# A change to a kernel

A Trainium2 kernel in Tile for eight cores. Each change is traced through the code before it is run; then its result is given, and at the end why.

## The inputs

From the reference program:

~~~python
D_MODEL = 1024
BATCH = 1
SEQ = 256
DEPTH = 2
HEAD_DIM = 64
N_HEADS = D_MODEL // HEAD_DIM
H_DIL = (N_HEADS * 3) // 8
H_FOX = (N_HEADS - H_DIL) // 2
H_SB = N_HEADS - H_DIL - H_FOX
DIL_PATTERNS = ((128, 1), (512, 4), (2048, 16))
BLOCK = 128
D_FF = ((8 * D_MODEL // 3 + 127) // 128) * 128
N_EXPERTS = 8
TOP_K = 2
N_DENSE = (DEPTH + 1) // 2
N_MOE = DEPTH // 2
PROJ_OUT = 3 * D_MODEL + H_FOX
EPS = 1e-6
NEG = -1e30
kernel_name = "hybrid_dilated_fox_stickbreaking_moe_block"
_drawn_inputs = setup_float32
def setup_float32(seed: int = 0) -> dict:
    key = jax.random.key(0)
    ks = jax.random.split(key, 16)
    f32 = jnp.float32
    sd = D_MODEL ** -0.5
    sf = D_FF ** -0.5
    return {
        "x": jax.random.normal(ks[0], (BATCH, SEQ, D_MODEL), f32),
        "mix_norm": 1.0 + 0.05 * jax.random.normal(ks[1], (DEPTH, D_MODEL), f32),
        "w_in": sd * jax.random.normal(ks[2], (DEPTH, D_MODEL, PROJ_OUT), f32),
        "forget_bias": 1.0 + 0.5 * jax.random.normal(ks[3], (DEPTH, H_FOX), f32),
        "head_norm": 1.0 + 0.05 * jax.random.normal(ks[4], (DEPTH, D_MODEL), f32),
        "w_out": sd * jax.random.normal(ks[5], (DEPTH, D_MODEL, D_MODEL), f32),
        "ffn_norm": 1.0 + 0.05 * jax.random.normal(ks[6], (DEPTH, D_MODEL), f32),
        "dense_w_gate": sd * jax.random.normal(ks[7], (N_DENSE, D_MODEL, D_FF), f32),
        "dense_w_up": sd * jax.random.normal(ks[8], (N_DENSE, D_MODEL, D_FF), f32),
        "dense_w_down": sf * jax.random.normal(ks[9], (N_DENSE, D_FF, D_MODEL), f32),
        "router_w": sd * jax.random.normal(ks[10], (N_MOE, D_MODEL, N_EXPERTS), f32),
        "moe_w_gate": sd * jax.random.normal(ks[11], (N_MOE, N_EXPERTS, D_MODEL, D_FF), f32),
        "moe_w_up": sd * jax.random.normal(ks[12], (N_MOE, N_EXPERTS, D_MODEL, D_FF), f32),
        "moe_w_down": sf * jax.random.normal(ks[13], (N_MOE, N_EXPERTS, D_FF, D_MODEL), f32),
        "final_norm": 1.0 + 0.05 * jax.random.normal(ks[14], (D_MODEL,), f32),
    }
def setup_float32(seed=0):
    import zlib
    import numpy as np
    out = dict(_drawn_inputs(seed))
    spreads = {}
    factors = {}
    for name, (base, spread) in spreads.items():
        noise = np.random.default_rng([zlib.crc32(name.encode()), seed]).standard_normal(out[name].shape)
        drawn = base * np.exp(spread * noise) if base else spread * noise
        out[name] = __import__('jax').numpy.asarray(drawn.astype(out[name].dtype))
    for name, factor in factors.items():
        out[name] = (out[name] * factor).astype(out[name].dtype)
    return out
def setup_inputs():
    return {k: jnp.asarray(v).astype(jnp.bfloat16) for k, v in setup_float32(0).items()}
~~~

## The kernel

This version passes the check below.

~~~python
import numpy as np
import ml_dtypes
import concourse.bass as bass
from concourse import mybir
BF = mybir.dt.bfloat16
F32 = mybir.dt.float32
FH = mybir.dt.float16
DI = mybir.DependencyInfo(mybir.DependencyClass.Sync, mybir.DependencyReason.DATA)
ACT = mybir.ActivationFunctionType
ALU = mybir.AluOpType
AX = mybir.AxisListType
CORES = ("core_a", "core_b", "hbm")
G8 = [list(range(8))]
EPS = 1e-6
NEG = -1e30
CAP = 128
NBLK = 22
SLOT_B = [8 + (c + 3) % 8 for c in range(8)]
def input_shard_spec():
    return {
        "w_out": (None, None, CORES),
        "dense_w_gate": (None, None, CORES),
        "dense_w_up": (None, None, CORES),
        "dense_w_down": (None, None, CORES),
        "moe_w_gate": (None, CORES, None, None),
        "moe_w_up": (None, CORES, None, None),
        "moe_w_down": (None, CORES, None, None),
    }
def _tables():
    q = np.arange(256)[:, None]
    k = np.arange(256)[None, :]
    d = q - k
    mult = ((d >= 0) & (d <= 128)).astype(np.float64)
    mult += (d >= 0) & (d % 4 == 0)
    mult += (d >= 0) & (d % 16 == 0)
    dil = np.where(mult > 0, np.log(np.maximum(mult, 1.0)), NEG).astype(np.float32)
    causal = np.where(d >= 0, 0.0, NEG).astype(np.float32)
    strict = np.where(d > 0, 0.0, NEG).astype(np.float32)
    def bf(m):
        return m.astype(ml_dtypes.bfloat16)
    masks = np.zeros((8, 128, 640), ml_dtypes.bfloat16)
    cst = np.zeros((8, 128, 32), np.float32)
    for c in range(8):
        sb = 1.0 if c < 5 else 0.0
        a = dil if c < 6 else causal
        a = np.concatenate([a[:128, :128], a[128:, :128]], axis=1)
        hi = bf(a)
        masks[c, :, 0:128] = bf((strict if c < 5 else causal)[:128, :128])
        masks[c, :, 128:384] = hi
        masks[c, :, 384:640] = bf(np.where(a > -1e29, a - hi.astype(np.float32), 0.0))
        cst[c, :, 0] = np.log(np.expm1(2.0 ** (-8.0 * (c + 1) / 6))) if c < 6 else 0.0
        cst[c, :, 1] = -1e4 if c < 5 else 0.0
        cst[c, 64:, 2] = sb * EPS ** 0.5
        cst[c, :, 3] = 1.0 - sb
        cst[c, :, 4] = -sb
        cst[c, :, 8 + c] = 1.0
        if c >= 6:
            cst[c, :, 16 + c - 6] = -1.0
        if c >= 5:
            cst[c, :, 21 + 2 + c - 5] = -1.0
    kk = np.arange(128)[:, None]
    kf = np.arange(128)[None, :]
    uu = np.zeros((128, 384), ml_dtypes.bfloat16)
    uu[:, 0:128] = np.eye(128)
    uu[:, 128:256] = kk <= kf
    uu[:, 256:384] = np.arange(1, 129)[None, :]
    return masks, cst, uu
class InOrder:
    def __init__(self, tc, eng):
        self._tc, self._eng = tc, eng
    def __getattr__(self, name):
        f = getattr(self._eng, name)
        def call(*a, **k):
            r = f(*a, **k)
            if hasattr(r, "ins"):
                self._tc.keep_in_program_order(r)
            return r
        return call
def kernel(tc, ins, outs):
    nc = tc.nc
    V, S, T, SP = (InOrder(tc, e) for e in (nc.vector, nc.scalar, nc.tensor, nc.sync))
    P = nc.gpsimd
    masks_np, cst_np, uu_np = _tables()
    masks_d = nc.inline_tensor(masks_np, name="attn_masks")
    cst_d = nc.inline_tensor(cst_np, name="core_consts")
    uu_d = nc.inline_tensor(uu_np, name="tri_consts")
    pid = nc.sync.partition_id()
    x = ins["x"]
    w_in = ins["w_in"]
    with tc.sbuf_pool(name="wt", bufs=1) as W, tc.sbuf_pool(name="act", bufs=1) as A, \
            tc.sbuf_pool(name="tmp", bufs=2) as B, tc.psum_pool(name="ps", bufs=1) as PS:
        def bank(i, shape, dtype=F32, name=None):
            return PS.tile(shape, dtype, tag=f"bank{i}", name=name or f"bank{i}")
        def after(d, anchor):
            if anchor is not None:
                tc.add_manual_dep(d.ins, anchor.ins.name, DI, reason="pace")
            return d
        xin = A.tile([128, 2, 1024], BF, name="xin", tag="g0")
        cold = W.tile([128, 256], BF, name="cold")
        V.memset(cold[:], 0.0)
        pcold = bank(7, [128, 256])
        for _ in range(10):
            T.matmul(pcold[:], cold[:, 0:128], cold[:], start=True, stop=True)
        uu = W.tile([128, 640], BF, name="uu")
        S.dma_start(out=uu[:, 0:128], in_=uu_d[:, 0:128])
        S.dma_start(out=xin[:, 1, :], in_=x[0, 128:256, :])
        wf = [W.tile([128, 8, 5], BF, name=f"wf{l}") for l in range(2)]
        S.preload_act_table_set("natural_log_exp_and_others")
        SP.dma_start(out=xin[:, 0, :], in_=x[0, 0:128, :])
        ident, U0, U1 = uu[:, 0:128], uu[:, 128:384], uu[:, 128:256]
        iota1, blk = uu[:, 384:512], uu[:, 512:640]
        onescol = uu[:, 256:257]
        offA = pid * 64
        offB = 512 + ((pid + 3) % 8) * 64
        wq, wk, wv, wo = [], [], [], []
        for l in range(2):
            wqk = W.tile([128, 2, 8, 128], BF, name=f"wqk{l}", tag=f"wqk{l}")
            wq.append(wqk[:, 0])
            wk.append(wqk[:, 1])
            wv.append(W.tile([128, 8, 128], BF, name=f"wv{l}"))
            wo.append(W.tile([128, 8, 128], BF, name=f"wo{l}"))
        cst = W.tile([128, 32], F32, name="cst")
        masks = W.tile([128, 1152], BF, name="masks")
        gv8 = W.tile([8, 128], BF, name="gv8")
        hng = W.tile([128, 2], BF, name="hng")
        def win_loads(l):
            src = w_in[l].rearrange("(k p) e -> p k e", p=128)
            return [(dst[:, :, 64 * s_:64 * s_ + 64], src[:, :, bass.ds(off + j * 1024, 64)])
                    for j, dst in ((2, wv[l]), (1, wk[l]), (0, wq[l])) for s_, off in ((0, offA), (1, offB))]
        def load_wf(l, anchor=None):
            src = w_in[l].rearrange("(k p) e -> p k e", p=128)
            after(SP.dma_start(out=wf[l][:], in_=src[:, :, 3072:3077]), anchor)
        def load_wo(l, anchor=None):
            src = ins["w_out"][l].rearrange("(h p) m -> p h m", p=64)
            after(SP.dma_start(out=wo[l][0:64, :, :], in_=src[:, 0:8, :]), anchor)
            after(SP.dma_start(out=wo[l][64:128, 0:5, :], in_=src[:, 11:16, :]), anchor)
            after(SP.dma_start(out=wo[l][64:128, 5:8, :], in_=src[:, 8:11, :]), anchor)
        SP.dma_start(out=gv8[:], in_=ins["mix_norm"][0].rearrange("(k p) -> k p", p=128))
        for n_, (o_, i_) in enumerate(win_loads(0)):
            SP.dma_start(out=o_, in_=i_)
            if n_ == 1:
                load_wf(0)
        pidg = P.partition_id()
        offAg = pidg * 64
        offBg = 512 + ((pidg + 3) % 8) * 64
        P.dma_start(out=cst[:], in_=cst_d[bass.ds(pidg, 1), :, :].rearrange("a p f -> (a p) f"))
        fb = W.tile([128, 2, 5], BF, name="fb")
        P.dma_start(out=fb[:], in_=ins["forget_bias"][:, :].partition_broadcast(128))
        msrc = masks_d[bass.ds(pid, 1), :, :].rearrange("a p f -> (a p) f")
        SP.dma_start(out=masks[:, 128:768], in_=msrc)
        SP.dma_start(out=uu[:, 128:256], in_=uu_d[:, 128:256])
        SP.dma_start(out=iota1, in_=uu_d[:, 256:384])
        gown = W.tile([128, 4], BF, name="gown")
        for l in range(2):
            P.dma_start(out=hng[0:64, l:l + 1], in_=ins["head_norm"][l, bass.ds(offAg, 64)].rearrange("(p o) -> p o", o=1))
            P.dma_start(out=hng[64:128, l:l + 1], in_=ins["head_norm"][l, bass.ds(offBg, 64)].rearrange("(p o) -> p o", o=1))
        for j, (nm, l) in enumerate((("mix_norm", 1), ("ffn_norm", 0), ("ffn_norm", 1))):
            P.dma_start(out=gown[:, j:j + 1], in_=ins[nm][l, bass.ds(pidg * 128, 128)].rearrange("(p o) -> p o", o=1))
        load_wo(0)
        wg0 = W.tile([128, 8, 352], BF, name="wg0", tag="wg0")
        wu0 = W.tile([128, 8, 352], BF, name="wu0", tag="wu0")
        wd0 = W.tile([128, 8, 3, 128], BF, name="wd0", tag="wd0")
        SP.dma_start(out=wg0[:], in_=ins["dense_w_gate"][0].rearrange("(k p) f -> p k f", p=128))
        SP.dma_start(out=wu0[:], in_=ins["dense_w_up"][0].rearrange("(k p) f -> p k f", p=128))
        dsrc = ins["dense_w_down"][0].rearrange("(c r) m -> c r m", r=352)
        SP.dma_start(out=wd0[:, :, 0:2, :], in_=dsrc[:, 0:256, :].rearrange("c (p j) m -> p c j m", j=2))
        rwb = W.tile([128, 8], BF, name="rwb")
        P.dma_start(out=rwb[:], in_=ins["router_w"][0, bass.ds(pidg * 128, 128), :])
        gfin = W.tile([128, 128], BF, name="gfin")
        P.dma_start(out=gfin[:], in_=ins["final_norm"][bass.ds(pidg * 128, 128)].partition_broadcast(128))
        wge = W.tile([128, 8, 2816], BF, name="wge")
        wue = W.tile([128, 8, 2816], BF, name="wue")
        wde_tags = [f"wde{i}" for i in range(7)] + ["wqk0", "wg0", "wu0", "wd0"]
        wde = []
        sg = ins["moe_w_gate"][0, 0].rearrange("(k p) f -> p k f", p=128)
        su = ins["moe_w_up"][0, 0].rearrange("(k p) f -> p k f", p=128)
        sd = ins["moe_w_down"][0, 0].rearrange("(b p) m -> p b m", p=128)
        chunks = []
        for g in range(6):
            f0, f1 = g * 512, min(2816, g * 512 + 512)
            for kh in range(2):
                chunks.append((wge[:, 4 * kh:4 * kh + 4, f0:f1], sg[:, 4 * kh:4 * kh + 4, f0:f1]))
            for kh in range(2):
                chunks.append((wue[:, 4 * kh:4 * kh + 4, f0:f1], su[:, 4 * kh:4 * kh + 4, f0:f1]))
            for b in range(4 * g, min(22, 4 * g + 4), 2):
                chunks.append((b, sd[:, b:b + 2, :]))
        def prefetch(n, anchor=None):
            while n > 0 and chunks:
                dst, src, *half = chunks.pop(0)
                if isinstance(dst, int):
                    wd_t = W.tile([128, 2, 1024], BF, name=f"wde_t{dst // 2}", tag=wde_tags[dst // 2])
                    wde.append(wd_t)
                    dst = wd_t[:]
                if n == 0.5 and not half:
                    m = dst.shape[1] // 2
                    chunks.insert(0, (dst[:, m:], src[:, m:], True))
                    dst, src, half = dst[:, 0:m], src[:, 0:m], [True]
                n -= 0.5 if half else 1
                after(SP.dma_start(out=dst, in_=src), anchor)
        class Exchange:
            def __init__(self, outs_, sems):
                self.cm = tc.collective(replica_groups=G8, shared_outs=[o[:] for o in outs_], sems=sems)
                self.cc, self.n, self.incs = self.cm.__enter__(), 0, []
            def gather(self, out, in_, pat, **kw):
                sem = self.cc.sems[self.n]
                self.n += 1
                k = dict(rearrange=pat) if kw.get("a2a") else dict(repeat=pat)
                inc = self.cc.remote_dma_broadcast_einops(out, in_, remote_sem=sem, **k)
                self.incs.append((sem, inc))
            def wait(self, *tiles):
                for (sem, inc), t_ in zip(self.incs, tiles):
                    self.cc.wait_inc(sem, inc, acquire=[t_[:]])
                self.incs = []
            def close(self):
                self.cm.__exit__(None, None, None)
        prefetch(1)
        ones = W.tile([128, 256], F32, name="ones")
        V.memset(ones[:], 1.0)
        V.memset(uu[:, 256:384], 1.0)
        V.memset(blk, 0.0)
        for h_ in range(2):
            V.memset(uu[64 * h_:64 * h_ + 64, 512 + 64 * h_:576 + 64 * h_], 1.0 / 64)
        V.memset(masks[:, 0:128], 0.0)
        V.memset(masks[:, 1024:1088], 1.0)
        P.tensor_scalar(masks[:, 1088:1152], ones[:, 0:64], cst[:, 3:4], None, op0=ALU.mult)
        P.tensor_scalar(masks[:, 768:896], ones[:, 0:128], cst[:, 4:5], None, op0=ALU.mult)
        P.tensor_scalar(masks[:, 896:1024], masks[:, 128:256], 0.0, None, op0=ALU.is_equal)
        P.tensor_tensor(masks[:, 896:1024], masks[:, 896:1024], ident, op=ALU.add)
        P.tensor_scalar(masks[:, 896:1024], masks[:, 896:1024], cst[:, 4:5], None, op0=ALU.mult)
        eps_t = W.tile([128, 1], F32, name="eps_t")
        V.memset(eps_t[:], EPS)
        identf = W.tile([128, 128], F32, name="identf")
        identh = W.tile([128, 128], FH, name="identh")
        g32 = W.tile([128, 8], F32, name="g32")
        gown32 = W.tile([128, 3], F32, name="gown32")
        hng32 = W.tile([128, 2], F32, name="hng32")
        wsel = [W.tile([128, 8, 2], BF, name=f"wsel{l}") for l in range(2)]
        wf_s = [W.tile([128, 8, 2], F32, name=f"wfs{l}") for l in range(2)]
        fbs = [W.tile([128, 2], F32, name=f"fbs{l}") for l in range(2)]
        def forget_cols(l):
            for j in range(2):
                sel = cst[:, 16 + 5 * j:21 + 5 * j]
                t5 = B.tile([128, 8, 5], F32, tag="t5", name="t5")
                V.tensor_tensor(t5[:], wf[l][:], sel.unsqueeze(1).to_broadcast([128, 8, 5]), op=ALU.mult)
                V.tensor_reduce(wf_s[l][:, :, j], t5[:], axis=AX.X, op=ALU.add)
                t6 = B.tile([128, 5], F32, tag="t6", name="t6")
                V.tensor_tensor(t6[:], fb[:, l, :], sel, op=ALU.mult)
                V.tensor_reduce(fbs[l][:, j:j + 1], t6[:], axis=AX.X, op=ALU.add)
            V.tensor_tensor(fbs[l][:], fbs[l][:], cst[:, 0:2], op=ALU.add)
            V.tensor_copy(wsel[l][:], wf_s[l][:])
        def warm(n, b=7, src=None):
            ps = bank(b, [128, 512])
            for _ in range(n):
                T.matmul(ps[:], ident, uu[:, 0:512] if src is None else src, start=True, stop=True)
        def rstd(out, ss, scale):
            tmp = B.tile([128, 8], F32, tag="rs", name="rs")
            n = ss.shape[-1]
            S.activation(tmp[:, 0:n], ss, ACT.Ln, bias=eps_t[:], scale=scale)
            S.activation(out, tmp[:, 0:n], ACT.Exp, scale=-0.5)
        def bcast_r(r_tok, ps, name):
            for t in range(2):
                T.matmul(ps[:, t * 128:(t + 1) * 128], r_tok[:, t:t + 1].to_broadcast([128, 128]), identf[:],
                         start=True, stop=True)
            R = A.tile([128, 256], F32, name=name, tag="R")
            V.tensor_copy(R[:], ps[:, 0:256])
            return R
        ss0 = A.tile([128, 2], F32, name="ss0")
        junk = A.tile([128, 1024], BF, name="junk", tag="k2")
        for t in range(2):
            S.activation(junk[:], xin[:, t, :], ACT.Square, accum_out=ss0[:, t:t + 1])
        r0 = A.tile([128, 2], F32, name="r0")
        rstd(r0[:], ss0[:], 1.0 / 1024)
        ghT = A.tile([128, 8, 256], FH, name="ghT0", tag="g1")
        V.tensor_copy(identf[:], ident)
        V.tensor_copy(identh[:], ident)
        pts = [bank(i, [128, 2, 256], BF) for i in range(4)]
        pgt = bank(4, [128, 8], BF)
        for t in range(2):
            for k in range(8):
                T.transpose(pts[k // 2][:, k % 2, t * 128:(t + 1) * 128], xin[:, t, k * 128:(k + 1) * 128], ident)
            if t == 0:
                T.transpose(pgt[:], gv8[:], ident[0:8, 0:8])
        V.tensor_copy(g32[:], pgt[:])
        hT = A.tile([128, 256], F32, name="hT_x", tag="hA")
        for k in range(8):
            V.tensor_scalar(ghT[:, k, :], pts[k // 2][:, k % 2, :], g32[:, k:k + 1], None, op0=ALU.mult)
        pxo = bank(5, [128, 256], BF)
        pidt = nc.tensor.partition_id()
        for t in range(2):
            T.transpose(pxo[:, t * 128:(t + 1) * 128], xin[:, t, bass.ds(pidt * 128, 128)], ident)
        S.copy(hT[:], pxo[:])
        warm(2, 7, xin[:, 1, 0:512])
        mB0, mB1 = masks[:, 128:256], masks[:, 0:128]
        mA, mL = masks[:, 256:512], masks[:, 512:768]
        def mask_t(ps, m0, m1, first):
            for b, m_ in enumerate((m0, m1, m0)):
                T.matmul(ps[:, b * 128:(b + 1) * 128], m_, ident, start=(first and b == 0), stop=False)
        def mask_z():
            zT = bank(4, [128, 384])
            mask_t(zT, mB0, mB1, True)
            return zT
        def mask_rest():
            sA, sB, zF, aT = (bank(i, [128, 384]) for i in (2, 3, 5, 6))
            for m_ in (mA, mL):
                T.matmul(sA[:, 0:256], ident, m_, start=(m_ is mA), stop=False)
                T.matmul(sA[:, 256:384], ident, m_[:, 0:128], start=False, stop=False)
            T.matmul(sB[:, 128:384], ident, masks[:, 0:256], start=True, stop=False)
            T.matmul(sB[:, 0:128], ident, mB0, start=False, stop=False)
            mask_t(zF, mB0, mB1, True)
            for m_ in (mA, mL):
                mask_t(aT, m_[:, 0:128], m_[:, 128:256], m_ is mA)
            return sA, sB, zF, aT
        def gh_bufs(name):
            return (A.tile([128, 8, 256], FH, name=f"ghT_{name}", tag=("g0" if name == "f0" else "g4")),
                    A.tile([128, 8, 2], F32, name=f"ssa_{name}"))
        def attention(l, ghT, r_tok, hcur):
            if l == 1:
                zT = mask_z()
                sA, sB, zF, aT = mask_rest()
            pv = bank(1, [128, 2, 130])
            def value_mm(ts=(0, 1)):
                for t in ts:
                    for k in range(8):
                        T.matmul(pv[:, t, 0:128], ghT[:, k, t * 128:(t + 1) * 128], wv[l][:, k, :],
                                 start=(k == 0), stop=(k == 7))
            vt = A.tile([128, 2, 128], FH, name=f"v{l}", tag="v")
            def value_out():
                for t in range(2):
                    S.mul(vt[:, t, :], pv[:, t, 0:128], r_tok[:, t:t + 1])
            if l == 0:
                forget_cols(0)
                value_mm()
                R = bcast_r(r_tok, bank(6, [128, 256]), "R0")
            y = A.tile([128, 2, 2], F32, name=f"y{l}", tag="y")
            ym = A.tile([128, 2, 2], F32, name=f"ym{l}", tag="ym")
            lf = A.tile([128, 2, 2], FH, name=f"lf{l}", tag="lf")
            def forget_mm():
                for t in range(2):
                    for k in range(8):
                        T.matmul(pv[:, t, 128:130], ghT[:, k, t * 128:(t + 1) * 128], wsel[l][:, k, :],
                                 start=(k == 0), stop=(k == 7))
            def forget_in():
                for t in range(2):
                    V.scalar_tensor_tensor(y[:, t, :], pv[:, t, 128:130], r_tok[:, t:t + 1], fbs[l][:], op0=ALU.mult, op1=ALU.add)
                V.tensor_scalar(ym[:], y[:], 40.0, None, op0=ALU.min)
            def forget_exp():
                S.activation(ym[:], ym[:], ACT.Exp)
            def forget_ln():
                S.activation(ym[:], ym[:], ACT.Ln, bias=ones[:, 0:1])
                V.tensor_tensor(lf[:], y[:], ym[:], op=ALU.max)
            if l == 1:
                forget_mm()
                forget_in()
                forget_exp()
            else:
                value_out()
            if l == 1:
                R = bcast_r(r_tok, bank(7, [128, 256]), "R1")
                forget_ln()
            pk, pq = bank(7, [128, 256]), bank(0, [128, 256])
            for ps, w in ((pk, wk[l]), (pq, wq[l]))[::1 - 2 * l]:
                for k in range(8):
                    T.matmul(ps[:], w[:, k, :], ghT[:, k, :], start=(k == 0), stop=(k == 7))
                if l == 0 and ps is pk:
                    forget_mm()
                    forget_in()
                    forget_exp()
                    forget_ln()
            if l == 0:
                zT = mask_z()
            kT = A.tile([128, 256], FH, name=f"kT{l}", tag="kT")
            qT = A.tile([128, 256], FH, name=f"qT{l}", tag="qT")
            if l == 0:
                V.tensor_tensor(kT[:], pk[:], R[:], op=ALU.mult)
            V.scalar_tensor_tensor(qT[:], pq[:], 0.125, R[:], op0=ALU.mult, op1=ALU.mult)
            if l == 1:
                V.tensor_tensor(kT[:], pk[:], R[:], op=ALU.mult)
            hA, hB = slice(0, 64), slice(64, 128)
            def q_bias(ps, s_):
                lb = [lf[:, t, s_:s_ + 1].to_broadcast([128, 128]) for t in range(2)]
                T.matmul(ps[:, 0:128], lb[0], U0[:, 0:128], start=False, stop=False)
                T.matmul(ps[:, 128:384], lb[0], U0, start=False, stop=False)
                T.matmul(ps[:, 256:384], lb[1], U1, start=False, stop=False)
            def t_bias(ps, s_):
                lb = [lf[:, t, s_:s_ + 1].to_broadcast([128, 128]) for t in range(2)]
                T.matmul(ps[:, 0:256], U1, lf[:, 0, s_:s_ + 1].to_broadcast([128, 256]), start=False, stop=False)
                T.matmul(ps[:, 256:384], U0[:, 128:256], lb[0], start=False, stop=False)
                T.matmul(ps[:, 256:384], U1, lb[1], start=False, stop=False)
            def t_scores(ps, h, last):
                T.matmul(ps[:, 0:256], kT[h, 0:128], qT[h, :], start=False, stop=False)
                T.matmul(ps[:, 256:384], kT[h, 128:256], qT[h, 128:256], start=False, stop=last)
            def q_scores(ps, h):
                T.matmul(ps[:, 128:384], qT[h, 128:256], kT[h, :], start=False, stop=False)
                T.matmul(ps[:, 0:128], qT[h, 0:128], kT[h, 0:128], start=False, stop=True)
            zc = A.tile([128, 384], F32, name=f"zc{l}", tag="f1")
            if l == 0:
                t_scores(zT, hB, True)
                sA, sB, zF, aT = mask_rest()
                S.activation(zc[:], zT[:], ACT.Abs)
            q_bias(sA, 0)
            q_bias(sB, 1)
            if l == 1:
                t_scores(zT, hB, True)
                S.activation(zc[:], zT[:], ACT.Abs)
            q_scores(sA, hA)
            q_scores(sB, hB)
            t_bias(aT, 0)
            t_scores(aT, hA, False)
            t_bias(zF, 1)
            t_scores(zF, hB, False)
            if l == 1:
                value_mm((0,))
            S.activation(zc[:], zc[:], ACT.Exp, scale=-1.0)
            S.activation(zc[:], zc[:], ACT.Ln, bias=ones[:, 0:1])
            if l == 1:
                S.mul(vt[:, 0, :], pv[:, 0, 0:128], r_tok[:, 0:1])
            nm = A.tile([128, 4], F32, name=f"nm{l}", tag="nm")
            nh = A.tile([128, 8], BF, name=f"nh{l}", tag="nh")
            def rowmax(s_, ps):
                m_ = nm[:, 2 * s_:2 * s_ + 2]
                V.tensor_reduce(m_[:, 1:2], ps[:, 128:384], axis=AX.X, op=ALU.max, negate=True)
                V.tensor_reduce(m_[:, 0:1], ps[:, 0:128], axis=AX.X, op=ALU.max, negate=True)
            def split_max():
                for s_ in range(2):
                    f_ = 1.0 if s_ == 0 else cst[:, 3:4]
                    V.tensor_scalar(nh[:, 4 * s_:4 * s_ + 2], nm[:, 2 * s_:2 * s_ + 2], f_, None, op0=ALU.mult)
                for s_ in range(2):
                    f_ = 1.0 if s_ == 0 else cst[:, 3:4]
                    V.scalar_tensor_tensor(nh[:, 4 * s_ + 2:4 * s_ + 4], nm[:, 2 * s_:2 * s_ + 2], f_,
                                           nh[:, 4 * s_:4 * s_ + 2], op0=ALU.mult, op1=ALU.subtract)
            def sub_max(s_, ps, last):
                for part in range(2):
                    n_ = [nh[:, 4 * s_ + 2 * part + t:4 * s_ + 2 * part + t + 1].to_broadcast([128, 128]) for t in range(2)]
                    for b, t in ((0, 0), (1, 1), (2, 1)):
                        T.matmul(ps[:, b * 128:(b + 1) * 128], n_[t], ident, start=False,
                                 stop=(last and part == 1 and b == 2))
            pT = [A.tile([128, 384], FH, name=f"pT{l}{s_}", tag=f"pT{s_}") for s_ in range(2)]
            sp = A.tile([128, 384], FH, name=f"sp{l}", tag="sp")
            tri, neg = masks[:, 896:1024], masks[:, 768:896]
            def softplus_out():
                V.scalar_tensor_tensor(sp[:], zT[:], 0.0, zc[:], op0=ALU.max, op1=ALU.add)
            def key_sums(last):
                T.matmul(zF[:, 128:256], neg, sp[:, 256:384], start=False, stop=False)
                T.matmul(zF[:, 0:256], tri, sp[:, 0:256], start=False, stop=False)
                T.matmul(zF[:, 256:384], tri, sp[:, 256:384], start=False, stop=last)
            if l == 0:
                softplus_out()
                key_sums(False)
            rowmax(0, sA)
            rowmax(1, sB)
            split_max()
            if l == 1:
                softplus_out()
            sub_max(0, aT, True)
            sub_max(1, zF, l == 0)
            if l == 1:
                value_mm((1,))
                key_sums(True)
                V.tensor_scalar(vt[:, 1, :], pv[:, 1, 0:128], r_tok[:, 1:2], None, op0=ALU.mult)
            S.activation(pT[0][:], aT[:], ACT.Exp)
            po, pden = bank(0, [128, 256]), bank(7, [128, 256])
            def values(s_):
                h = slice(64 * s_, 64 * s_ + 64)
                dn = masks[:, 1024 + 64 * s_:1088 + 64 * s_]
                for ps, l0, l1 in ((pden, dn, dn), (po, vt[:, 0, h], vt[:, 1, h])):
                    T.matmul(ps[h, :], l0, pT[s_][:, 0:256], start=True, stop=False)
                    T.matmul(ps[h, 128:256], l1, pT[s_][:, 256:384], start=False, stop=True)
            S.activation(pT[1][:], zF[:], ACT.Exp)
            values(0)
            values(1)
            sq = A.tile([128, 2, 256], BF, name=f"sqo{l}", tag="shsq2")
            S.activation(sq[:, 0, :], pden[:], ACT.Square, bias=cst[:, 2:3], scale=EPS ** 0.5)
            if l == 0:
                V.tensor_copy(hng32[:, 0:1], hng[:, 0:1])
            S.activation(sq[:, 1, :], po[:], ACT.Square)
            ptot = bank(1, [128, 256])
            T.matmul(ptot[:], blk, sq[:, 0, :], start=True, stop=False)
            T.matmul(ptot[:], blk, sq[:, 1, :], start=False, stop=True)
            rn = A.tile([128, 256], F32, name=f"rn{l}", tag="rn")
            S.activation(rn[:], ptot[:], ACT.Ln)
            S.activation(rn[:], rn[:], ACT.Exp, scale=-0.5)
            oT = A.tile([128, 256], FH, name=f"oT{l}", tag="oT")
            send = V.scalar_tensor_tensor(oT[:], po[:], hng32[:, l:l + 1], rn[:], op0=ALU.mult, op1=ALU.mult)
            oall = A.tile([128, 8, 256], FH, name=f"oall{l}", tag=("g2" if l == 0 else "g0"))
            if l == 0:
                nxt = gh_bufs("f0")
                ex = Exchange([oall, *nxt], 3)
            else:
                lga = A.tile([128, 8, 18], F32, name="lga")
                tka = A.tile([128, 8, 2, 128], FH, name="tka", tag="g1")
                nxt = (tka, lga)
                ex = Exchange([oall, *nxt], 3)
            ex.gather(oall[:], oT[:], "R p f -> S p R f")
            ex.wait(oall)
            warm(12)
            if l == 0:
                V.tensor_copy(gown32[:], gown[:, 0:3])
                V.tensor_copy(hng32[:, 1:2], hng[:, 1:2])
            hg = scaled(hcur, 1 if l == 0 else 2, f"a{l}")
            ph = bank(1, [128, 256])
            for c in range(8):
                T.matmul(ph[:], wo[l][:, c, :], oall[:, c, :], start=(c == 0), stop=(c == 7))
            return ph, hg, send, ex, nxt
        def scaled(hT, gcol, name):
            hg = A.tile([128, 256], F32, name=f"hg_{name}", tag="R")
            V.tensor_scalar(hg[:], hT[:], gown32[:, gcol:gcol + 1], None, op0=ALU.mult)
            return hg
        def share_h(ps, hT, hg, hnew, gcol, name, ex, bufs):
            gh = A.tile([128, 256], FH, name=f"gh_{name}", tag="sgh")
            V.scalar_tensor_tensor(gh[:], ps[:], gown32[:, gcol:gcol + 1], hg[:], op0=ALU.mult, op1=ALU.add)
            V.tensor_tensor(hnew[:], ps[:], hT[:], op=ALU.add)
            sq = A.tile([128, 256], BF, name=f"hsq_{name}", tag="shsq")
            S.activation(sq[:], hnew[:], ACT.Square)
            warm(4)
            pss = bank(0, [128, 2])
            for t in range(2):
                T.matmul(pss[:, t:t + 1], sq[:, t * 128:(t + 1) * 128], onescol, start=True, stop=True)
            ssl = A.tile([128, 2], F32, name=f"ssl_{name}")
            send = V.tensor_copy(ssl[:], pss[:])
            ghT, ssa = bufs
            ex.gather(ghT[:], gh[:], "R p f -> S p R f")
            ex.gather(ssa[:], ssl[:], "R p f -> S p R f")
            ex.wait(ghT, ssa)
            ex.close()
            ss = A.tile([128, 2], F32, name=f"ss_{name}")
            V.tensor_reduce(ss[:], ssa[:].rearrange("p r t -> p t r"), axis=AX.X, op=ALU.add)
            r = A.tile([128, 2], F32, name=f"r_{name}")
            rstd(r[:], ss[:], 1.0 / 1024)
            return ghT, r, send
        ph, hg, send, ex, nxt = attention(0, ghT, r0, hT)
        after(SP.dma_start(out=wd0[0:96, :, 2, :], in_=dsrc[:, 256:352, :].rearrange("c p m -> p c m")), send)
        load_wf(1, send)
        win1 = win_loads(1)
        for o_, i_ in win1[0:1]:
            after(SP.dma_start(out=o_, in_=i_), send)
        h1 = A.tile([128, 256], F32, name="h1", tag="hB")
        uT, r1, send = share_h(ph, hT, hg, h1, 1, "f0", ex, nxt)
        for o_, i_ in win1[1:6]:
            after(SP.dma_start(out=o_, in_=i_), send)
        prefetch(0.5, send)
        warm(5)
        S.preload_act_table_set("silu_and_others")
        hids, halls = [], []
        fcols = [slice(0, 256, 2), slice(1, 256, 2), slice(256, 352)]
        pgu = [[bank(i, [128, 256]) for i in bs] for bs in ((1, 5), (2, 0), (3, 6))]
        gss = [B.tile([128, 256], F32, name=f"gs{j}", tag=("us" if j == 2 else "gs")) for j in range(3)]
        def ffn_mm(j, i, w, ks=range(8)):
            m = (128, 128, 96)[j]
            for k in ks:
                T.matmul(pgu[j][i][0:m], w[:, k, fcols[j]], uT[:, k, :], start=(k == 0), stop=(k == 7))
        def ffn_gate(j):
            m = (128, 128, 96)[j]
            V.tensor_tensor(gss[j][0:m], pgu[j][0][0:m], R1[0:m], op=ALU.mult)
            S.activation(gss[j][0:m], gss[j][0:m], ACT.Silu)
        def ffn_hid(j):
            m = (128, 128, 96)[j]
            hid = A.tile([128, 256], FH, name=f"hid{j}", tag=f"shid{j}")
            V.tensor_tensor(gss[j][0:m], gss[j][0:m], R1[0:m], op=ALU.mult)
            hids.append(hid)
            halls.append(A.tile([128, 8, 256], FH, name=f"hall{j}", tag=f"g{j + 1}"))
            return V.tensor_tensor(hid[0:m], gss[j][0:m], pgu[j][1][0:m], op=ALU.mult)
        ffn_mm(0, 0, wg0, range(4))
        R1 = bcast_r(r1, bank(4, [128, 256]), "R_f0")
        ffn_mm(0, 0, wg0, range(4, 8))
        for j in range(3):
            if j:
                ffn_mm(j, 0, wg0)
            ffn_gate(j)
            ffn_mm(j, 1, wu0)
            send = ffn_hid(j)
        nxt = gh_bufs("m1")
        ex = Exchange([*halls, *nxt], 5)
        for j, m in enumerate((128, 128, 96)):
            ex.gather(halls[j][0:m], hids[j][0:m], "R p f -> S p R f")
        ex.wait(*halls)
        prefetch(1.5, send)
        S.preload_act_table_set("natural_log_exp_and_others")
        forget_cols(1)
        rw = W.tile([128, 8], F32, name="rw")
        V.tensor_scalar(rw[:], rwb[:], gown32[:, 2:3], None, op0=ALU.mult)
        warm(2)
        hg = scaled(h1, 0, "d")
        pd = bank(4, [128, 256])
        for j, m in enumerate((128, 128, 96)):
            for c in range(8):
                T.matmul(pd[:], wd0[0:m, c, j, :], halls[j][0:m, c, :], start=(j == 0 and c == 0), stop=(j == 2 and c == 7))
        h2 = A.tile([128, 256], F32, name="h2", tag="hA")
        uT, r2, send = share_h(pd, h1, hg, h2, 0, "m1", ex, nxt)
        load_wo(1, send)
        prefetch(6.5, send)
        ph, hg, send, ex, nxt = attention(1, uT, r2, h2)
        prefetch(2, send)
        h3 = A.tile([128, 256], F32, name="h3", tag="hB")
        gub = [bank(2 + i, [128, 4, 128]) for i in range(4)]
        for t_ in gub:
            V.memset(t_[:], 0.0)
        gh3 = A.tile([128, 256], FH, name="gh3", tag="sgh")
        V.tensor_tensor(h3[:], ph[:], h2[:], op=ALU.add)
        V.scalar_tensor_tensor(gh3[:], ph[:], gown32[:, 2:3], hg[:], op0=ALU.mult, op1=ALU.add)
        sq3 = A.tile([128, 256], BF, name="sq3", tag="shsq")
        S.activation(sq3[:], h3[:], ACT.Square)
        plg = bank(0, [128, 2, 9])
        ptk = bank(7, [128, 2, 128], FH)
        tok = A.tile([128, 2, 128], FH, name="tok", tag="shid2")
        for t in range(2):
            T.matmul(plg[:, t, 0:8], h3[:, t * 128:(t + 1) * 128], rw[:], start=True, stop=True)
        for t in range(2):
            T.matmul(plg[:, t, 8:9], sq3[:, t * 128:(t + 1) * 128], onescol, start=True, stop=True)
        for t in range(2):
            T.transpose(ptk[:, t, :], gh3[:, t * 128:(t + 1) * 128], identh[:])
        lgl = A.tile([128, 18], F32, name="lgl")
        V.tensor_copy(lgl[:], plg[:].rearrange("p t e -> p (t e)"))
        send = V.tensor_copy(tok[:], ptk[:])
        tka, lga = nxt
        ex.gather(lga[:], lgl[:], "R p f -> S p R f")
        ex.gather(tka[:], tok[:], "R p t f -> S p R t f")
        ex.wait(lga, tka)
        ex.close()
        prefetch(100, send)
        warm(5)
        lgs = A.tile([128, 2, 9], F32, name="lgs")
        V.tensor_reduce(lgs[:].rearrange("p t e -> p (t e)"), lga[:].rearrange("p r x -> p x r"), axis=AX.X, op=ALU.add)
        r3 = A.tile([128, 2], F32, name="r3")
        rstd(r3[:], lgs[:, :, 8], 1.0 / 1024)
        top = A.tile([128, 2, 8], F32, name="top")
        lsel = A.tile([128, 2, 8], F32, name="lsel")
        lo = A.tile([128, 2], F32, name="lo")
        V.tensor_tensor(lsel[:], lgs[:, :, 0:8], cst[:, 8:16].unsqueeze(1).to_broadcast([128, 2, 8]), op=ALU.mult)
        V.max(top[:, 0, :], lgs[:, 0, 0:8])
        V.tensor_reduce(lo[:], lsel[:], axis=AX.X, op=ALU.add)
        V.max(top[:, 1, :], lgs[:, 1, 0:8])
        msk = A.tile([128, 2], BF, name="msk")
        V.tensor_tensor(msk[:], lo[:], top[:, :, 1], op=ALU.is_ge)
        mskb = msk
        ppos = bank(1, [128, 2])
        T.matmul(ppos[:, 0:1], U0[:, 0:128], mskb[:, 0:1], start=True, stop=True)
        T.matmul(ppos[:, 1:2], U0[:, 128:256], mskb[:, 0:1], start=True, stop=False)
        T.matmul(ppos[:, 1:2], U1, mskb[:, 1:2], start=False, stop=True)
        pcnt = bank(0, [1, 1])
        for t in range(2):
            T.matmul(pcnt[:], mskb[:, t:t + 1], onescol, start=(t == 0), stop=(t == 1))
        pm = A.tile([128, 2], F32, name="pm")
        dd = A.tile([128, 2, 2], F32, name="dd")
        V.tensor_tensor(dd[:, :, 0], top[:, :, 1], top[:, :, 0], op=ALU.subtract)
        V.tensor_tensor(dd[:, :, 1], lo[:], top[:, :, 0], op=ALU.subtract)
        V.tensor_tensor(dd[:], dd[:], r3[:].unsqueeze(2).to_broadcast([128, 2, 2]), op=ALU.mult)
        S.activation(dd[:], dd[:], ACT.Exp)
        cov = A.tile([1, 1], F32, name="cov")
        cnt = A.tile([1, 3], mybir.dt.int32, name="cnt")
        S.preload_act_table_set("silu_and_others")
        V.tensor_tensor(pm[:], ppos[:], msk[:], op=ALU.mult)
        oh = A.tile([128, 2, CAP], FH, name="oh", tag="shsq")
        og = A.tile([128, 2, CAP], FH, name="og", tag="shid0")
        def one_hots(dst, pos, val):
            for t in range(2):
                V.tensor_scalar(dst[:, t, :], iota1[:, 0:CAP], pos[:, t:t + 1], val[:, t:t + 1], op0=ALU.is_equal, op1=ALU.mult)
        one_hots(oh, pm, r3)
        V.tensor_scalar(cnt[:, 1:2], pcnt[:], 1.0, float(CAP), op0=ALU.max, op1=ALU.min)
        V.tensor_copy(cnt[:, 0:1], pcnt[:])
        V.tensor_scalar(cov[:], pcnt[:], -float(CAP), 512.0, op0=ALU.add, op1=ALU.mult)
        V.tensor_scalar(cnt[:, 2:3], cov[:], 1.0, 512.0, op0=ALU.max, op1=ALU.min)
        ug = A.tile([128, 8, CAP], BF, name="ug", tag="k2")
        def gather_tokens(pugs, sel, ug):
            for qd in range(4):
                pug = pugs[qd]
                for kk in range(2):
                    for t in range(2):
                        T.matmul(pug[:, kk, 0:CAP], tka[:, 2 * qd + kk, t, :], sel[:, t, :], start=(t == 0), stop=(t == 1))
                (V.tensor_copy if qd % 2 == 0 else S.copy)(ug[:, 2 * qd:2 * qd + 2, :], pug[:, 0:2, 0:CAP])
        def gates(dst):
            V.tensor_scalar(dst[:], dd[:, :, 0], 1.0, None, op0=ALU.add)
            V.reciprocal(dst[:], dst[:])
            V.tensor_tensor(dst[:], dst[:], dd[:, :, 1], op=ALU.mult)
        sgs = [B.tile([128, 4, CAP], FH, tag="sgt", name=f"sgt{i}") for i in range(2)]
        hds = [B.tile([128, 4, CAP], FH, tag="hd", name=f"hd{i}") for i in range(2)]
        def load_count(i, engines, lo, hi):
            loads, vals = nc.values_load_multi_w_load_instructions(
                cnt[:, i:i + 1], engines=engines, min_val=lo, max_val=hi,
                skip_runtime_bounds_check_because="a count of the 256 tokens, or clamped")
            for ld in loads:
                tc.keep_in_program_order(ld)
            return vals[0]
        def proj(g, w, ps, ncol=None):
            for b in range(min(NBLK, 4 * g + 4) - 4 * g):
                f0 = (4 * g + b) * 128
                for k in range(8):
                    o_, i_ = ps[:, b, 0:CAP], ug[:, k, :]
                    if ncol is not None:
                        o_, i_ = o_.shape_from_register(ncol), i_.shape_from_register(ncol)
                    T.matmul(o_, w[:, k, f0:f0 + 128], i_, start=(k == 0), stop=(k == 7))
        def silu(g):
            nb = min(NBLK, 4 * g + 4) - 4 * g
            S.activation(sgs[g % 2][:, 0:nb, :], gub[2 * (g % 2)][:, 0:nb, 0:CAP], ACT.Silu)
        def gated(g):
            nb = min(NBLK, 4 * g + 4) - 4 * g
            V.tensor_tensor(hds[g % 2][:, 0:nb, :], sgs[g % 2][:, 0:nb, :], gub[1 + 2 * (g % 2)][:, 0:nb, 0:CAP], op=ALU.mult)
        def down_mm(py, b, hf, hd=None):
            hd = hds[b // 4 % 2] if hd is None else hd
            w = wde[b // 2][:, b % 2, :].rearrange("p (k h f) -> p h k f", h=2, f=64)[:, hf]
            T.matmul(py[hf][0:CAP].rearrange("p (k f) -> p k f", f=64), hd[:, b % 4, :], w,
                     start=(b == 0), stop=(b == NBLK - 1))
        def down(py, g):
            for b in range(4 * g, min(NBLK, 4 * g + 4)):
                for hf in range(2):
                    down_mm(py, b, hf)
        gather_tokens([bank(i, [128, 2, CAP]) for i in (1, 0, 6, 7)], oh, ug)
        ncol, nov = nc.tensor.shape_register(0), nc.tensor.shape_register(1)
        T.move_shape([ncol], [((1, load_count(1, [mybir.EngineType.PE], 1, CAP)),)])
        gate = A.tile([128, 2], F32, name="gate")
        gates(gate)
        one_hots(og, pm, gate)
        ogT = A.tile([128, 2, 128], FH, name="ogT", tag="shid1")
        py = [bank(6, [128, 512]), bank(7, [128, 512])]
        pog = bank(0, [128, 2, 128], FH)
        yov = [A.tile([128, 512], BF, name=f"yov{hf}", tag=("hA" if hf == 0 else "R")) for hf in range(2)]
        ogT2 = A.tile([128, 2, 128], BF, name="ogT2")
        for t_ in (*yov, ogT2):
            P.memset(t_[:], 0.0)
        pos2 = A.tile([128, 2], F32, name="pos2")
        gate2 = A.tile([128, 2], F32, name="gate2")
        sel2 = A.tile([128, 2, CAP], FH, name="sel2", tag="shid2")
        ug2 = A.tile([128, 8, CAP], BF, name="ug2", tag="g4")
        hid2 = [A.tile([128, w], FH, name=f"hid2{i}", tag=f"g{2 + i}") for i, w in enumerate((2048, 768))]
        n_all = load_count(0, mybir.ALL_ENGINES, 0, 256)
        flat = [t_[0:CAP].rearrange("p s f -> p (s f)") for t_ in gub]
        def second_hidden():
            V.tensor_scalar(pos2[:], pm[:], -float(CAP), None, op0=ALU.add)
            one_hots(sel2, pos2, r3)
            gather_tokens(gub, sel2, ug2)
            for c in range(6):
                f0 = c * 512
                n = min(512, 2816 - f0)
                hid = hid2[c // 4][0:CAP, f0 % 2048:f0 % 2048 + n]
                pg, pu = flat[2 * (c % 2)][:, 0:n], flat[1 + 2 * (c % 2)][:, 0:n]
                for w, ps in ((wge, pg), (wue, pu)):
                    for k in range(8):
                        T.matmul(ps, ug2[:, k, :], w[:, k, f0:f0 + n], start=(k == 0), stop=(k == 7))
                S.activation(hid, pg, ACT.Silu)
                V.tensor_tensor(hid, hid, pu, op=ALU.mult)
        def second_down(pyo):
            gates(gate2)
            one_hots(sel2, pos2, gate2)
            for g in range(6):
                bs = range(4 * g, min(NBLK, 4 * g + 4))
                for b in bs:
                    T.matmul(gub[g % 2][:, b % 4, 0:CAP], hid2[b // 16][0:CAP, b % 16 * 128:b % 16 * 128 + 128],
                             identh[0:CAP, 0:CAP], start=(b % 4 == 0), stop=(b == bs[-1]))
                V.tensor_copy(sgs[g % 2][:, 0:len(bs), :], gub[g % 2][:, 0:len(bs), 0:CAP])
                for b in bs:
                    for hf in range(2):
                        down_mm(pyo, b, hf, sgs[g % 2])
            for hf in range(2):
                S.copy(yov[hf][0:CAP], pyo[hf][0:CAP])
            for t in range(2):
                T.matmul(gub[2][0:CAP, t, :], sel2[:, t, :], identh[:], start=(t == 0), stop=(t == 1))
            V.tensor_copy(ogT2[0:CAP], gub[2][0:CAP, 0:2, :])
        for g in range(6):
            proj(g, wge, gub[2 * (g % 2)], ncol)
            silu(g)
            if g == 5:
                S.preload_act_table_set("natural_log_exp_and_others")
                for b in range(16, 20):
                    down_mm(py, b, 0)
            proj(g, wue, gub[1 + 2 * (g % 2)], ncol)
            gated(g)
            if g == 0:
                for t in range(2):
                    T.transpose(pog[0:CAP, t, :], og[:, t, :], identh[:])
                V.tensor_copy(ogT[0:CAP], pog[0:CAP])
                T.move_shape([nov], [((1, load_count(2, [mybir.EngineType.PE], 1, 512)),)])
            if 0 < g < 5:
                down(py, g - 1)
            if g == 1:
                with tc.If(n_all > CAP):
                    second_hidden()
            if g == 2:
                pyo = [bank(hf, [128, 512]) for hf in range(2)]
                with tc.If(n_all > CAP):
                    second_down(pyo)
        fin_ss = A.tile([128, 2, 2], F32, name="fin_ss")
        gfv = gfin[:].rearrange("p (h f) -> p h f", h=2)
        ybs = [A.tile([128, 512], FH, name=f"yb{hf}", tag=("k2" if hf == 0 else "shsq2")) for hf in range(2)]
        yps = [A.tile([128, 8, 2, 64], FH, name=f"yp{hf}", tag=("g0" if hf == 0 else "g4")) for hf in range(2)]
        yrs = [A.tile([128, 8, 2, 64], FH, name=f"yr{hf}", tag=("g1" if hf == 0 else "f1")) for hf in range(2)]
        for b in range(16, 20):
            down_mm(py, b, 1)
        for hf in range(2):
            for b in range(20, NBLK):
                down_mm(py, b, hf)
            S.copy(ybs[hf][0:CAP], py[hf][0:CAP])
        for hf in range(2):
            for t in range(2):
                pc = gub[2 * t + hf][:].rearrange("p s f -> p (s f)")
                T.matmul(pc, ogT[0:CAP, t, :], ybs[hf][0:CAP], start=True, stop=False)
                T.matmul(pc.shape_from_register(nov), ogT2[:, t, :], yov[hf][:].shape_from_register(nov), start=False, stop=True)
                (V.tensor_copy if t == 0 else S.copy)(yps[hf][:, :, t, :], pc.rearrange("p (s f) -> p s f", f=64))
        pf = [bank(hf, [128, 2, 64]) for hf in range(2)]
        for hf in range(2):
            for t in range(2):
                T.matmul(pf[hf][:, t, :], h3[:, t * 128:(t + 1) * 128], identf[:, hf * 64:hf * 64 + 64],
                         start=(t == 0), stop=False)
        fall = [A.tile([128, 8, 2, 64], FH, name=f"fall{hf}", tag=f"g{2 + hf}") for hf in range(2)]
        fsa = A.tile([128, 8, 4], F32, name="fsa")
        ex = Exchange([*yrs, *fall, fsa], 5)
        for hf in range(2):
            ex.gather(yrs[hf][:], yps[hf][:], "R p S t f -> S p R t f", a2a=True)
        ex.wait(*yrs)
        warm(2, 6)
        fins = []
        for hf in range(2):
            for rr in range(8):
                T.matmul(pf[hf][:], identh[:], yrs[hf][:, rr], start=False, stop=(rr == 7))
            jk = A.tile([128, 2, 64], F32, name=f"jk{hf}", tag="sp")
            fin = A.tile([128, 2, 64], FH, name=f"fin{hf}", tag=f"pT{hf}")
            if hf == 0:
                V.tensor_tensor(fin[:], pf[hf][:], gfv[:, hf].unsqueeze(1).to_broadcast([128, 2, 64]), op=ALU.mult)
            for t in range(2):
                S.activation(jk[:, t, :], pf[hf][:, t, :], ACT.Square, accum_out=fin_ss[:, hf, t:t + 1])
            if hf == 1:
                V.tensor_tensor(fin[:], pf[hf][:], gfv[:, hf].unsqueeze(1).to_broadcast([128, 2, 64]), op=ALU.mult)
            fins.append(fin)
        ex.gather(fall[0][:], fins[0][:], "R p t f -> S p R t f")
        ex.gather(fsa[:], fin_ss[:].rearrange("p h t -> p (h t)"), "R p f -> S p R f")
        ex.gather(fall[1][:], fins[1][:], "R p t f -> S p R t f")
        ex.wait(fall[0], fsa, fall[1])
        ex.close()
        fss = A.tile([128, 2], F32, name="fss")
        V.tensor_reduce(fss[:], fsa[:].rearrange("p r (h t) -> p t r h", h=2), axis=AX.XY, op=ALU.add)
        rf = A.tile([128, 2], F32, name="rf")
        rstd(rf[:], fss[:], 1.0 / 1024)
        ot = A.tile([128, 2, 8, 2, 64], BF, name="ot", tag="g1")
        for hf, t in ((0, 0), (1, 0), (0, 1), (1, 1)):
            src, dst = fall[hf][:, :, t, :], ot[:, t, :, hf, :]
            if (hf, t) == (1, 1):
                S.mul(dst, src, rf[:, t:t + 1])
            else:
                V.tensor_scalar(dst, src, rf[:, t:t + 1], None, op0=ALU.mult)
        for t in range(2):
            (SP, S)[t].dma_start(out=outs[0][0, t * 128:(t + 1) * 128, :], in_=ot[:, t].rearrange("p r h f -> p (r h f)"))
~~~

## The check

Each version is built for the chip and then run in the instruction-level simulator with its race detector on. The run must end, and the outputs must be finite and agree with the reference within bounds. A version can fail by a data race, a semaphore race, a deadlock, NaN or inf, wrong values, a read of memory that it has not written, or a refusal by the build. The simulator fills memory that was never written with NaN and refuses most reads of bytes that still belong to an earlier tile. Tile gives a tile its slot at its first write; tiles of one tag take their slots in the order in which the code first writes them, while other ready work may be reordered; a deadlock over slots is found when the kernel is built.

## Change 1, to the kernel above

~~~diff
--- before.py
+++ after.py
@@ -131,10 +131,10 @@
             src = w_in[l].rearrange("(k p) e -> p k e", p=128)
             after(SP.dma_start(out=wf[l][:], in_=src[:, :, 3072:3077]), anchor)
         def load_wo(l, anchor=None):
-            src = ins["w_out"][l].rearrange("(h p) m -> p h m", p=64)
-            after(SP.dma_start(out=wo[l][0:64, :, :], in_=src[:, 0:8, :]), anchor)
-            after(SP.dma_start(out=wo[l][64:128, 0:5, :], in_=src[:, 11:16, :]), anchor)
-            after(SP.dma_start(out=wo[l][64:128, 5:8, :], in_=src[:, 8:11, :]), anchor)
+            src = ins["w_out"][l].rearrange("(h i j) m -> (h i) (j m)", i=8, j=8)
+            dst = wo[l].rearrange("p j m -> p (j m)")
+            for p0, p1, r0 in ((0, 64, 0), (64, 104, 88), (104, 128, 64)):
+                after(SP.dma_start(out=dst[p0:p1], in_=src[r0:r0 + p1 - p0]), anchor)
         SP.dma_start(out=gv8[:], in_=ins["mix_norm"][0].rearrange("(k p) -> k p", p=128))
         for n_, (o_, i_) in enumerate(win_loads(0)):
             SP.dma_start(out=o_, in_=i_)
@@ -204,7 +204,8 @@
             def gather(self, out, in_, pat, **kw):
                 sem = self.cc.sems[self.n]
                 self.n += 1
-                k = dict(rearrange=pat) if kw.get("a2a") else dict(repeat=pat)
+                k = dict(rearrange=pat) if kw.pop("a2a", False) else dict(repeat=pat)
+                k.update(kw)
                 inc = self.cc.remote_dma_broadcast_einops(out, in_, remote_sem=sem, **k)
                 self.incs.append((sem, inc))
             def wait(self, *tiles):
@@ -213,7 +214,7 @@
                 self.incs = []
             def close(self):
                 self.cm.__exit__(None, None, None)
-        prefetch(1)
+        prefetch(2)
         ones = W.tile([128, 256], F32, name="ones")
         V.memset(ones[:], 1.0)
         V.memset(uu[:, 256:384], 1.0)
@@ -357,21 +358,20 @@
             if l == 1:
                 R = bcast_r(r_tok, bank(7, [128, 256]), "R1")
                 forget_ln()
+            kT = A.tile([128, 256], FH, name=f"kT{l}", tag="kT")
+            qT = A.tile([128, 256], FH, name=f"qT{l}", tag="qT")
             pk, pq = bank(7, [128, 256]), bank(0, [128, 256])
             for ps, w in ((pk, wk[l]), (pq, wq[l]))[::1 - 2 * l]:
                 for k in range(8):
                     T.matmul(ps[:], w[:, k, :], ghT[:, k, :], start=(k == 0), stop=(k == 7))
                 if l == 0 and ps is pk:
+                    V.tensor_tensor(kT[:], pk[:], R[:], op=ALU.mult)
                     forget_mm()
                     forget_in()
                     forget_exp()
                     forget_ln()
             if l == 0:
                 zT = mask_z()
-            kT = A.tile([128, 256], FH, name=f"kT{l}", tag="kT")
-            qT = A.tile([128, 256], FH, name=f"qT{l}", tag="qT")
-            if l == 0:
-                V.tensor_tensor(kT[:], pk[:], R[:], op=ALU.mult)
             V.scalar_tensor_tensor(qT[:], pq[:], 0.125, R[:], op0=ALU.mult, op1=ALU.mult)
             if l == 1:
                 V.tensor_tensor(kT[:], pk[:], R[:], op=ALU.mult)
@@ -484,14 +484,15 @@
             oall = A.tile([128, 8, 256], FH, name=f"oall{l}", tag=("g2" if l == 0 else "g0"))
             if l == 0:
                 nxt = gh_bufs("f0")
-                ex = Exchange([oall, *nxt], 3)
+                ex = Exchange([oall, *nxt], 4)
             else:
                 lga = A.tile([128, 8, 18], F32, name="lga")
                 tka = A.tile([128, 8, 2, 128], FH, name="tka", tag="g1")
                 nxt = (tka, lga)
-                ex = Exchange([oall, *nxt], 3)
-            ex.gather(oall[:], oT[:], "R p f -> S p R f")
-            ex.wait(oall)
+                ex = Exchange([oall, *nxt], 4)
+            for h in (hA, hB):
+                ex.gather(oall[h], oT[h], "R (i j) f -> S (R i) j f", sizes={"j": 8})
+            ex.wait(oall, oall)
             warm(12)
             if l == 0:
                 V.tensor_copy(gown32[:], gown[:, 0:3])
@@ -587,7 +588,7 @@
         h2 = A.tile([128, 256], F32, name="h2", tag="hA")
         uT, r2, send = share_h(pd, h1, hg, h2, 0, "m1", ex, nxt)
         load_wo(1, send)
-        prefetch(6.5, send)
+        prefetch(7, send)
         ph, hg, send, ex, nxt = attention(1, uT, r2, h2)
         prefetch(2, send)
         h3 = A.tile([128, 256], F32, name="h3", tag="hB")
~~~

### Trace

1. The hunks, in the diff's order.
 - `load_wo` changes the row-to-partition map of `wo[l]` ([128, 8, 128] BF). It remains three SP loads, into partitions 0:64, 64:104 and 104:128.
 - `Exchange.gather` pops `a2a` and forwards the other keywords, here `sizes`.
 - The first `prefetch(1)` becomes `prefetch(2)`.
 - In `attention`, the `kT`/`qT` tiles are made earlier. For layer 0, `kT` is computed right after the key projection (bank 7, tile `R`).
 - The two attention exchanges take 4 semaphores instead of 3. `oall` (tag g2 or g0) is filled by two gathers with a new layout and waited on twice.
 - `prefetch(6.5, send)` becomes `prefetch(7, send)`.

2. `load_wo` source: `"(h i j) m -> (h i) (j m)", i=8, j=8`. The per-core shard is 1024 rows by 128 columns, so h = 16 and the view is [128, 1024]. Row = 64h + 8i + j.
 - Source partition 0 holds rows 0..7, partition 63 holds rows 504..511, and partition 127 holds rows 1016..1023.
 - Merging (j m) requires rows of 128 to be adjacent. They are if each core holds its shard as its own array; the printed lines only give `(None, None, CORES)`.
 - The triples are (0,64,0), (64,104,88) and (104,128,64). Their lengths are 64, 40 and 24, with sources 0:64, 88:128 and 64:88. All 128 destination partitions are covered once.
 - In heads, destination 0:64 holds 0..7, 64:104 holds 11..15 and 104:128 holds 8..10.
 - The destination `wo[l].rearrange(...)` is taken on the tile itself, without `[:]`. Rearranging a tensor handle is a documented form. The result is [128, 1024], and a partition slice matches the source shape.

3. Does the gather put the same (head, dimension) on the same (partition, c) as `wo`? The line is `ex.gather(oall[h], oT[h], "R (i j) f -> S (R i) j f", sizes={"j": 8})`.
 - Input is [64, 256], so (i j) = 64 and i = 8. Output is [64, 8, 256], so (R i) = 64 and j = 8. Both shapes fit.
 - Core R writes `oall[8R+i, j, :]` from its `oT[8i+j, :]`.
 - Slot A: `offA = pid * 64`, so core R has head R, and partition 8R+i, column j is row 64R+8i+j. `wo[8R+i, j]` holds that row. Trip R=0, i=0, j=0 gives row 0. R=3, i=5, j=2 gives partition 29 and row 234 on both sides. R=7, i=7, j=7 gives row 511.
 - Slot B: the head is 8 + (R+3)%8. R=0 has head 11, destination partitions 64..71, and `wo` there holds source 88..95, which is head 11. R=4 has head 15 at 96..103, source 120..127. R=5 has head 8 at 104..111, source 64..71. R=7 has head 10 at 120..127, source 80..87. All agree.
 - `for c in range(8): T.matmul(ph[:], wo[l][:, c, :], oall[:, c, :], ...)` now sums over j in c and over (head, i) in partitions. That covers all 1024 rows once. The product is unchanged.

4. Does the DMA pattern step partitions in a later dim? The Trainium skill's DMA page warns that an SBUF pattern whose non-leading dim steps whole partitions mis-addresses.
 - The source (i j) has i stepping 8 partitions and j stepping 1. As (i j) it is one run of 64 consecutive partitions, expressible as a [64, 256] pattern with partitions in dim 0.
 - The destination for core R is 8 consecutive partitions with j and f inside the row: 8 × 256 FP16 = 4096 bytes. Its later dims stay in the row.
 - Both sides walk the elements in the order i, j, f. A correct lowering exists. Whether the einops helper keeps i and j apart on the source is not in the printed lines, so this stays a residual risk rather than a finding.

5. Are the destination bytes disjoint and fully written? Cores write partitions 8R..8R+7 in the first half and 64+8R..64+8R+7 in the second, all 4096 bytes each. Eight cores × 8 × 2 = 128 partitions. No byte is unwritten or written twice. A DMA has no quadrant rule on its start partition in these loads and sends, and the matmul still starts at partition 0.

6. Semaphores. `gather` takes `self.cc.sems[self.n]`.
 - Layer 0: n = 0 and 1 for the halves, then `share_h` uses 2 (`ghT`) and 3 (`ssa`); count 4. Layer 1: 0 and 1, then `lga` 2 and `tka` 3; count 4.
 - `wait` zips `incs` with the tiles. `ex.wait(oall, oall)` gives two tiles for two entries, so neither increment is dropped. Passing `oall` once would have left the second half unwaited.
 - Each half has its own semaphore, so no wait can be met by the other half's increments.

7. Can a matmul read the second half after only the first wait? Both waits run `acquire=[t_[:]]` over the whole of `oall`. Both are traced before the `wo` matmuls, which read all partitions and therefore follow both acquires. The first acquire names bytes still in flight, but no instruction reads them between the waits; `warm(12)` writes bank 7 from `ident` and `uu`. Closed by `ex.wait(oall, oall)`.

8. Is `oT` safe while two sends read it? It is written once per layer by `send`, over all 128 partitions, before either gather. The next `oT` is written in layer 1, under the same tag, and its first write waits for the last use of this one.

9. The keyword change. The final call passes only `a2a=True`; the pop removes it, giving `rearrange=pat` and nothing extra. Gathers without keywords get `repeat=pat`. Only the new calls carry `sizes`, whose acceptance by the helper is unseen.

10. Early `kT` in layer 0. `V.tensor_tensor(kT[:], pk[:], R[:], op=ALU.mult)` reads bank 7 after its eight matmuls, and `R` was written before by `bcast_r`.
 - It has one PSUM input and an SBUF output, which is legal on VectorE.
 - The list order for l = 0 is pk first, then pq, and the tile, made before the loop, exists when used. The old line is gone, so there is no double write.
 - On T the next work is `forget_mm` in bank 1, which needs `wsel` from `forget_cols(0)`, earlier on V. V then waits for `forget_mm`, which waits on nothing after `kT`. No cycle.
 - Layer 1 keeps its later line with the same tiles.

11. Prefetch counts. There are 35 chunks; each full group is four gate/up chunks and two `wde` chunks.
 - `prefetch(2)` takes 0 and 1, both `wge` group 0. `prefetch(0.5)` takes half of chunk 2. `prefetch(1.5)` takes the other half, then chunk 3 whole.
 - `prefetch(7)` takes 4..10, including `wde` 0, 1 and 2. `prefetch(2)` takes 11 (`wde` 3) and 12. `prefetch(100)` takes the rest.
 - Before the last call only tags wde0..wde3 are used. The reused tags `wqk0`, `wg0`, `wu0` and `wd0` are `wde` 7..10, still taken in `prefetch(100)` after their last reads. `wde` is appended in index order.
 - No tile grows, so the space is unchanged.

12. Weighing. Row mapping, coverage, semaphore counts and queue order all close. The riskiest new access is the partition-regrouping gather into `oall`. Its values match `load_wo` for every R, and `ex.wait(oall, oall)` orders it before the matmuls. What remains is the unseen lowering of `(i j)` and the `sizes` keyword, a refusal or wrong values at worst. The forecast is a pass.

Verdict before the run: it passes the check (chance of passing: 77 in 100).

### Result

The version passed the check.

## Why change 1 passed

A near version read memory that it had not written, or went out of bounds:

~~~text
concourse.bass_interp.WorkerFailure: Worker process crashed during simulation: 1 (exit code 1), 2 (exit code 1), 3 (exit code 1), 4 (exit code 1), 5 (exit code 1), 6 (exit code 1), 7 (exit code 1), 8 (exit code 1)
Worker 1 raised ValueError: wo0_131: access pattern [[16384, 8], [1, 8192]] at element offset 0, with 2-byte elements, spans bytes [0, 16384) of each partition, counted from the tensor's first byte there, but the tensor's bytes there are [0, 2048). On trn2 a run past the end does not wrap into the next partition: it lands on whatever is allocated after the tensor in the same one. Keep the access inside the tensor, or allocate one tensor that covers the whole range
[cut]
~~~

From that version to this one:

~~~diff
--- before.py
+++ after.py
@@ -132,8 +132,8 @@
             after(SP.dma_start(out=wf[l][:], in_=src[:, :, 3072:3077]), anchor)
         def load_wo(l, anchor=None):
-            src = ins["w_out"][l].rearrange("(h i j) m -> h i (j m)", i=8, j=8)
-            dst = wo[l].rearrange("(c s i) j m -> s c i (j m)", c=8, s=2)
-            for s_, c0, c1, h0 in ((0, 0, 8, 0), (1, 0, 5, 11), (1, 5, 8, 8)):
-                after(SP.dma_start(out=dst[s_, c0:c1], in_=src[h0:h0 + c1 - c0]), anchor)
+            src = ins["w_out"][l].rearrange("(h i j) m -> (h i) (j m)", i=8, j=8)
+            dst = wo[l].rearrange("p j m -> p (j m)")
+            for p0, p1, r0 in ((0, 64, 0), (64, 104, 88), (104, 128, 64)):
+                after(SP.dma_start(out=dst[p0:p1], in_=src[r0:r0 + p1 - p0]), anchor)
         SP.dma_start(out=gv8[:], in_=ins["mix_norm"][0].rearrange("(k p) -> k p", p=128))
         for n_, (o_, i_) in enumerate(win_loads(0)):
@@ -485,12 +485,13 @@
             if l == 0:
                 nxt = gh_bufs("f0")
-                ex = Exchange([oall, *nxt], 3)
+                ex = Exchange([oall, *nxt], 4)
             else:
                 lga = A.tile([128, 8, 18], F32, name="lga")
                 tka = A.tile([128, 8, 2, 128], FH, name="tka", tag="g1")
                 nxt = (tka, lga)
-                ex = Exchange([oall, *nxt], 3)
-            ex.gather(oall[:], oT[:], "R (a j) f -> S (R a) j f", sizes={"j": 8})
-            ex.wait(oall)
+                ex = Exchange([oall, *nxt], 4)
+            for h in (hA, hB):
+                ex.gather(oall[h], oT[h], "R (i j) f -> S (R i) j f", sizes={"j": 8})
+            ex.wait(oall, oall)
             warm(12)
             if l == 0:
~~~

The near version broke in the load of `wo`, whose rows must match the order in which the exchange delivers `oall`. The near version's single gather `"R (a j) f -> S (R a) j f"` put core R on 16 consecutive partitions, 8 for each of its two heads. Its weights were therefore loaded through `"(c s i) j m -> s c i (j m)"`, several blocks in one DMA, with c stepping 16 partitions and i stepping one partition in a later dim.

The message shows that destination. Step 16384 is 16 rows of 1024 elements, and the run `[1, 8192]` is i merged with (j m): 16384 bytes, where a partition of `wo0` has 2048. The message says that such a run does not wrap into the next partition, and the Trainium skill's DMA page gives the rule behind it: partitions come from dim 0 only, and later steps stay inside the partition's row.

The passing version sends `oT[h]` by halves, so `oall` holds slot A in partitions 0:64 and slot B in 64:128. `wo` then needs only three whole ranges: `((0, 64, 0), (64, 104, 88), (104, 128, 64))` through `dst[p0:p1]`, one row of 1024 elements per partition.

Both sides put row j of eight-row block i of a head in the same partition and column, so the matmuls over c still sum all 1024 rows. The second gather is paid for by 4 semaphores and `ex.wait(oall, oall)`.

The trace in hindsight. The forecast was right. Steps 2 and 3 decided it: they match `wo` to `oall` core by core and show contiguous partition ranges. Step 4 applied the partition rule only to the gather; the near version broke it in the `wo` destination, which step 2's shape check closes without citing the rule.

Step 9 is false in "The final call passes only `a2a=True`": two calls pass it, in the loop over `yrs`, and the last gather, of `fall[1]`, passes none. Its conclusion holds.

Open doubts settled in the simulator: `sizes` is accepted and `(i j)` lowers rightly. Step 4's lowering and step 2's contiguous shard rested on unprinted lines; step 5's "A DMA has no quadrant rule" cites nothing. The chip was not run.

To carry over. When a DMA's SBUF side is regrouped across partitions, check that only dim 0 steps partitions and that each later run fits in one partition's row; then match the new partition order with the operand it is multiplied by.
